# A change to a kernel

A Trainium2 kernel in raw Bass. Each change is traced through the code before it is run; then its result is given, and at the end why.

## The inputs

From the reference program:

~~~python
D_MODEL = 1024
BATCH = 1
SEQ = 512
DEPTH = 1
N_META = 16
BLOCK = 128
N_PAD = BLOCK - N_META
HG_HEADS = 4
HG_DK = 128
HG_DV = 128
HG_WIDTH = HG_HEADS * HG_DK
AT_QHEADS = 8
AT_KVHEADS = 2
AT_GROUP = AT_QHEADS // AT_KVHEADS
AT_HDIM = 64
AT_WIDTH = AT_QHEADS * AT_HDIM
AT_KV_WIDTH = AT_KVHEADS * AT_HDIM
WINDOW = 128
IN_COLS = 4 * HG_WIDTH + AT_WIDTH + 2 * AT_KV_WIDTH + 2 * D_MODEL
PK_HEADS = 8
N_KEYS = 128
N_EXPERTS = N_KEYS * N_KEYS
D_QUERY = 256
D_HALF = D_QUERY // 2
TOPK = 16
TOK_BLOCK = 256
EPS = 1e-6
kernel_name = "hybrid_hgrn2_swa_sink_peer_block"
_drawn_inputs = setup_inputs
def setup_inputs(seed: int = 0) -> dict:
    key = jax.random.key(seed)
    ks = jax.random.split(key, 17)
    f32 = jnp.float32
    nrm = lambda k, shape, s: jax.random.normal(k, shape, f32) * s
    return {
        "x": nrm(ks[0], (BATCH, SEQ, D_MODEL), 1.0),
        "meta_tokens": nrm(ks[1], (N_META, D_MODEL), 1.0),
        "mix_norm_g": 1.0 + nrm(ks[2], (DEPTH, D_MODEL), 0.02),
        "w_in": nrm(ks[3], (DEPTH, D_MODEL, IN_COLS), D_MODEL ** -0.5),
        "b_gate": nrm(ks[4], (DEPTH, 2 * D_MODEL), 0.02),
        "hg_lb_logits": nrm(ks[5], (DEPTH + 1, HG_WIDTH), 0.1),
        "hg_norm_g": 1.0 + nrm(ks[6], (DEPTH, HG_HEADS * HG_DV), 0.02),
        "attn_sinks": nrm(ks[7], (DEPTH, AT_QHEADS), 0.5),
        "w_branch_hg": nrm(ks[8], (DEPTH, HG_HEADS * HG_DV, D_MODEL), (HG_HEADS * HG_DV) ** -0.5),
        "w_branch_attn": nrm(ks[9], (DEPTH, AT_WIDTH, D_MODEL), AT_WIDTH ** -0.5),
        "w_out": nrm(ks[10], (DEPTH, D_MODEL, D_MODEL), D_MODEL ** -0.5),
        "ffn_norm_g": 1.0 + nrm(ks[11], (DEPTH, D_MODEL), 0.02),
        "peer_w_q": nrm(ks[12], (DEPTH, D_MODEL, PK_HEADS * D_QUERY), D_MODEL ** -0.5),
        "peer_subkeys": nrm(ks[13], (DEPTH, PK_HEADS, 2, N_KEYS, D_HALF), D_HALF ** -0.5),
        "peer_u": nrm(ks[14], (DEPTH, N_EXPERTS, D_MODEL), D_MODEL ** -0.5),
        "peer_v": nrm(ks[15], (DEPTH, N_EXPERTS, D_MODEL), 0.5),
        "final_norm_g": 1.0 + nrm(ks[16], (D_MODEL,), 0.02),
    }
def setup_inputs(seed=0):
    import zlib
    import numpy as np
    out = dict(_drawn_inputs(seed))
    spreads = {}
    factors = {'b_gate': 4.14, 'hg_norm_g': 2.715, 'attn_sinks': 61.629, 'final_norm_g': 8.19}
    for name, (base, spread) in spreads.items():
        noise = np.random.default_rng([zlib.crc32(name.encode()), seed]).standard_normal(out[name].shape)
        drawn = base * np.exp(spread * noise) if base else spread * noise
        out[name] = __import__('jax').numpy.asarray(drawn.astype(out[name].dtype))
    for name, factor in factors.items():
        out[name] = (out[name] * factor).astype(out[name].dtype)
    return out
~~~

## The kernel

This version passes the check below. Parts that the changes do not touch are left out, as marked.

~~~python
from contextlib import ExitStack
import concourse.bass as bass
from concourse import mybir
F32 = mybir.dt.float32
F32R = mybir.dt.float32r
U32 = mybir.dt.uint32
BF16 = mybir.dt.bfloat16
ALU = mybir.AluOpType
ACT = mybir.ActivationFunctionType
AX_X = mybir.AxisListType.X
P = 128
D = 1024
# ... lines 13 to 15 left out
META = 16
LEN = META + TOK
# ... lines 18 to 26 left out
BAND = 2 * P
KEYS = BAND + META
CUR = P + META
KEY_ROW = (TOK // P) * CUR
# ... lines 31 to 56 left out
BATCH = 8
PB = GT // BATCH
EXTRA = GT
XP = EXTRA // GT
UCOLS = DENSE - EXTRA
UP = UCOLS // GT
QUAD = P // GT
PIECES = [*range(XP, NPIECE), *range(XP)]
NBATCH = DENSE // BATCH
NMAIN = UCOLS // BATCH
XBATCH = NBATCH - NMAIN
FILL = (5, 5, 6)
GROUP = len(FILL)
U_TOP = 20
LAG = 56
NGROUP = NMAIN // GROUP
U_FILL = 2 * NGROUP + 1
LOOPED = 4
U_AFTER = LAG - U_TOP - U_FILL
NPAIR = NK - LAG
assert NMAIN % GROUP == 2 and U_TOP % 2 == 0 and NPAIR % 2 == 0
SUMS_POS, SUMS_I, SUMS_J = U_TOP - 6, U_TOP - 5, U_TOP - 3
U_BY_POOL = LAG - 4
G_FIRST = 12
ITEMS = 2 * P
SLOTS = 4
ITEMS_FIRST = SLOTS
DOTS = 32
FIN_LOAD = NK - 13
FIN_AT = NK - 6
GATES_TURN = 24
GATES_HG = 24
GATES_MID = 8
GATES_AHEAD = 3
GATES_AT = 256
# ... lines 92 to 99 stand in the diff
SQUARES_FIRST = 3
SCAN_AT = 9
WARM = 9
PER = P // CH
assert GATES_TURN + TT * GATES_HG + GATES_MID + GATES_AT == N_GATE * 3 * DC
EARLY = 2 * P
FIRST, SECOND, REST = slice(0, EARLY), slice(EARLY, 2 * EARLY), slice(2 * EARLY, D)
SLOT = (0, 2, 4, 6, 1, 3, 5, 7)
YROW = 544
SINGLE_TURNS = 3
WROW = 1088
NEAR = 32
SPLIT = (("hi", "hi"), ("hi", "lo"), ("lo", "hi"))
def need(eng, semaphore, value):
    if not (isinstance(value, int) and value <= 0):
        eng.wait_ge(semaphore, value)
def pair_done(p):
    return p + 1 + p // 4
def meta_done(tt):
    return 5 * tt + 5
def gates_before(n):
    return GATES_TURN + TT * GATES_HG + GATES_MID + min(GATES_AT, GATES_AT * n // (HEADS + 1))
def gate_blocks_done(first, last):
    return range(first // (3 * DC), last // (3 * DC))
def items_before(m):
    paired = ITEMS_FIRST + (45 * min(m, NPAIR) + 15) // 16
    return min(ITEMS, paired + max(m - NPAIR, 0))
def extra_before(batch):
    return min(EXTRA, 4 * batch // 5)
def batch_tokens(batch):
    return (EXTRA + batch * BATCH) % DENSE
class Chain:
    def __init__(self, eng, sem):
        self.eng, self.sem, self.count = eng, sem, 0
    def mark(self, ins):
# ... lines 135 to 141 left out
def build(nc, xT, x, params, sinks, ffn_g, final_g, wstream, uT, u, v, gates_dram, acc_dram, out):
    ctx = ExitStack()
    with ctx:
        BASE = 16512
        def at(name, shape, dt, offset):
            return nc.alloc_sbuf_tensor_at(name, shape, dt, offset=BASE + offset)
        def sem(name):
            return ctx.enter_context(nc.semaphore(name))
        C, A, B, Z, G0, RING, E, X = 0, 8192, 41984, 58880, 104960, 137728, 163328, 180224
        ident = at("ident", [P, P], F32, C)
        ones = at("ones", [P, P], F32, C + 512)
        iota = at("iota", [P, P], F32, C + 1024)
        bandmask = at("bandmask", [P, KEYS], F32, C + 1536)
        chunkmask = at("chunkmask", [P, CH], F32, C + 2624)
        par = at("par", [P, 36], F32, C + 2752)
        sink = at("sink", [P, AQ], F32, C + 2944)
        eps = at("eps", [P, 1], F32, C + 2976)
        lbw = at("lbw", [P, 6, HH], F32, C + 3008)
        rowstat = at("rowstat", [P, 3, TT], F32, C + 3104)
        atstat = at("atstat", [P, 3, 2], F32, C + 3168)
        ecol = at("ecol", [P, HH, NCH], F32, C + 3200)
        sd = at("sd", [P, LEN], F32, C + 3456)
        rstd = at("rstd", [P, LEN], F32, C + 5568)
        Y_END = A + 64 + 2 * DC * YROW * 4
        mix_g, hg_g = par[:, 0:8], par[:, 8:12]
        lb_logits = par[:, 12:20].rearrange("p (r h) -> p r h", r=2)
        b_gate = par[:, 20:36]
        y = {k: at("y" + k, [P, DC, YROW], F32R, A + 64 + i * DC * YROW * 4) for i, k in enumerate(("hi", "lo"))}
        xt = at("xt", [P, DC, LEN], F32, E)
        xsq = at("xsq", [P, DC, LEN], F32, G0)
        zm = at("zm", [P, Z_META, LEN], F32, Z)
        zr = at("zr", [P, Z_REST, TOK], F32, Z + Z_META * LEN * 4)
        f_z, v_z, ak_z, av_z = zm[:, 0:4], zm[:, 4:8], zm[:, 8], zm[:, 9]
        q_z, og_z, aq_z = zr[:, 0:4], zr[:, 4:8], zr[:, 8:12]
        gates = at("gates", [P, N_GATE, TOK], F32, G0)
        raw = at("raw", [P, 2, D], F32, RING)
        w = {k: at("w" + k, [P, 2, WROW], F32R, RING + 8192 + i * WROW * 8) for i, k in enumerate(("hi", "lo"))}
        wz = {k: at("wz" + k, [P, 2, 2, WROW // 2], F32R, RING + 8192 + i * WROW * 8 + 128) for i, k in enumerate(("hi", "lo"))}
        decay = at("decay", [P, HH, LEN], F32, Y_END)
        inv = at("inv", [P, HH, LEN], F32, X)
        starts = at("starts", [P, HH, LEN], F32, X)
        kk = at("kk", [P, HH, LEN], F32, E)
        qi = at("qi", [P, HH, TOK], F32, E + 8448)
        knat = at("knat", [P, TT, 512], F32, Z)
        vnat = at("vnat", [P, TT, 512], F32, X + 12544)
        vmeta = at("vmeta", [CH, 512], F32, X + 20736)
        avmeta = at("avmeta", [P, P], F32R, X + 30144)
        key_hi = at("key_hi", [P, 2, KEY_ROW], F32R, Y_END + HH * LEN * 4)
        key_lo = [at("key_lo0", [P, KEY_ROW], F32R, Y_END + HH * LEN * 4 + 8 * KEY_ROW),
                  at("key_lo1", [P, KEY_ROW], F32R, X + 22784)]
# ... lines 192 to 203 stand in the diff
        within = at("within", [P, 2, HH, P], F32, X + 8448)
        o_nat = at("o_nat", [P, 512], F32, C + 3456)
        o_sq = at("o_sq", [P, PER, P], F32, X + 26048)
        o_stat = at("o_stat", [P, 3, NCH], F32, C + 7680)
        o_hg = at("o_hg", [P, HH, TOK], F32, Y_END)
        osig = at("osig", [P, HH, TOK], F32, Z + 8448)
        ohg = {k: at("ohg" + k, [P, HH, TOK], F32R, Z + i * 8192) for i, k in enumerate(("hi", "lo"))}
        oat = {k: at("oat" + k, [P, 4, TOK], F32R, E + i * 8192) for i, k in enumerate(("hi", "lo"))}
        m = {k: at("m" + k, [P, DC, TOK], F32R, A + i * 16384) for i, k in enumerate(("hi", "lo"))}
        mtmp = at("mtmp", [P, 2, 2, TOK], F32, B)
        held = {c: {k: at(f"held{c}{k}", [P, D], F32R, o + i * 4096) for i, k in enumerate(("hi", "lo"))}
                for c, o in zip(HELD, (B, B + 8192, E + 36864))}
        acc = at("acc", [P, TT, D], F32, Z + Z_META * LEN * 4 + 8192)
        ynat = at("ynat", [P, TT, D], F32, E)
        ffn_row = at("ffn_row", [P, D], F32, E + 32768)
        ysq = at("ysq", [P, 2, D], F32, A)
        hT = {k: at("hT" + k, [P, DC, TOK], F32R, G0 + i * 16384) for i, k in enumerate(("hi", "lo"))}
        keyparts = at("keyparts", [P, 2, RS, NK], F32R, E + 16384)
        keys = {"hi": keyparts[:, 0], "lo": keyparts[:, 1]}
        halfscore = at("halfscore", [P, 2, TT, 2, NK], F32, 60416 + 8 * UCOLS * 4)
        q2 = {k: at("q2" + k, [P, 2, TOK], F32R, A + i * 4096) for i, k in enumerate(("hi", "lo"))}
        score = at("score", [P, 2, TT, NK], F32, A + 8192)
        scut = at("scut", [P, 2, TT, NK], F32, A + 12288)
        top_v = at("top_v", [P, TT, RS, TOP], F32, A + 16384)
        top_i = at("top_i", [P, TT, RS, TOP], U32, A + 20480)
        top_f = at("top_f", [P, TT, RS, TOP], F32, A + 24576)
        step_f = at("step_f", [P, TT, RS, TOP], F32, A + 28672)
        cand = at("cand", [P, TT * RH, CAND], F32, A + 32768)
        ccut = at("ccut", [P, TT * RH, CAND], F32, A + 39168)
        best = at("best", [P, TT, RH, TOP], F32, E + 4096)
        pos_u = at("pos_u", [P, TT * RH, TOP], U32, E + 6144)
        ei = at("ei", [P, TT, RH, TOP], F32, E + 8192)
        picks = TT * RH * TOP
        steps = [at("steps0", [P, 14, picks], F32R, A), at("steps1", [P, 8, picks], F32R, A + 32768),
                 at("steps2", [P, 8, picks], F32R, E + 16384)]
        below = at("below", [P, 8, picks], F32R, E + 32768)
        clip = at("clip", [P, picks], F32R, A + 49152)
        identr = at("identr", [P, P], F32R, C + 4480)
# ... lines 242 to 244 left out
        gidx = at("gidx", [P, P], U32, C + 3456)
        dots = at("dots", [P, P], F32, C + 3968)
        pick_w = at("pick_w", [P, P], F32, C + 4480)
        col_g = at("col_g", [P, DENSE], F32, C + 4992)
        hot_w = at("hot_w", [P, 2, 2, BATCH // 2, NK, 2], BF16, 52224)
        hot_l = at("hot_l", [P, 2, 2, BATCH // 2, NK, 2], BF16, E + 4096)
        lanes = at("lanes", [P, NK, 2], BF16, C + 1536)
        ident_w = at("ident_w", [P, P], BF16, C + 2560)
        tab_ji = at("tab_ji", [P, 2, TT - 1, P], BF16, E + 10240)
        tab_g = at("tab_g", [P, 3, TT - 1, P], BF16, E + 4096)
        tab_x = at("tab_x", [EXTRA, 3, P], BF16, C + 4992)
# ... lines 256 to 261 left out
        act3 = [at(f"act3_{i}", [P, UCOLS], F32, o) for i, o in enumerate((C + 6528, E + 12288, E + 14848, 58880))]
        act4 = at("act4", [P, 2 * DC, TOK], F32, G0)
        gidx_x = at("gidx_x", [P, EXTRA], U32, C + 7936)
        dots_x = at("dots_x", [P, EXTRA], F32, C + 8064)
# ... lines 266 to 304 left out
        ps = ctx.enter_context(nc.psum_tensor("ps", [P, 8, 512], F32))
        vec, poo = sem("vec"), sem("poo")
        names = """g_first key_split key_ok query_hi query_ok ones_ok par_in sink_in acc_in fin_in consts early_in early_in1 mid_in mid_in1 early_hi early_lo xsq_ok xadd_ok xsum_ok sd_ok rstd_ok z_copied gate_copied yhi_ok y_ok w_hi w_lo w_used z_out
            gate_out lb_exp lb_max f_sig og_sig turned_ok upd_mm state_ok wsc_mm within_ok
            o_mm o_sum osd_ok on_ok ot_mm gate_sig ohg_f ohg_hi ohg_ok asc_mm amax aexp anorm atr_mm atr_out apv_mm
# ... lines 310 to 314 left out
        S = {n: sem(n) for n in names.split()}
# ... lines 316 to 331 left out
        def key_step(c, a):
            return step_f[:].rearrange("p t (h c) a -> p t h c a", c=2)[:, :, :, c, a:a + 1].to_broadcast([P, TT, RH, TOP])
        @block.sync
        def _(sp):
# ... lines 336 to 350 left out
            sp.dma_start(sink[:], sinks.to_broadcast([P, AQ])).then_inc(S["sink_in"], 16)
# ... lines 352 to 368 left out
            def next_v(m):
                need(sp, S["v_lo"], m - 1)
                sp.dma_start(vraw[:, m % 2, :], v[m * P:(m + 1) * P]).then_inc(v_in[m % 2], 16)
            def next_gates(g, half):
                need(sp, S["prod_ok"], (g - 1) * GRP)
# ... lines 374 to 398 left out
            for m in range(NK):
# ... lines 400 to 412 left out
                if m == FIN_LOAD:
                    sp.wait_ge(S["u_mm"], NK)
                    sp.wait_ge(S["prod_ok"], LAG + HOLE_STORES[-1] + 1)
                    sp.dma_start(fin_g[:], final_g.to_broadcast([P, D])).then_inc(S["fin_in"], 16)
# ... lines 417 to 423 left out
        def _(pool):
# ... lines 425 to 428 left out
            pool.memset(ident[:], 0.0)
# ... lines 430 to 432 left out
            chain.done(pool.affine_select(out=ident[:], in_=ident[:], compare_op=ALU.not_equal, fill=1.0,
# ... lines 434 to 436 left out
            chain.done(pool.affine_select(out=bandmask[:, CUR:KEYS], in_=bandmask[:, CUR:KEYS], compare_op=ALU.is_ge,
# ... lines 438 to 445 left out
                pool.tensor_tensor(dst["lo"], raw[:, k, :], dst["hi"].bitcast(F32), ALU.subtract).then_inc(S["w_lo"], 1)
            def spread_lo(n, k):
                pool.wait_ge(S["w_hi"], n + 1)
                pool.tensor_tensor(spaced(k, "lo"), loaded(k), spaced(k, "hi").bitcast(F32), ALU.subtract).then_inc(S["w_lo"], 1)
# ... lines 450 to 452 left out
            def scale_block(own, copied, count, ok):
                pool.wait_ge(S[copied], count)
                scale = rstd[:, LEN - own.shape[-1]:LEN].unsqueeze(1)
# ... lines 456 to 465 left out
            for k in range(4):
# ... lines 467 to 470 left out
                pool.tensor_tensor(own, own, rstd[:].unsqueeze(1), ALU.mult).then_inc(S["z_out"], 1)
# ... lines 472 to 478 left out
            for t in range(2):
                spread_lo(T_GATE + t + 2, t % 2)
                scale_block(gates[:, t:t + 1], "gate_copied", t + 1, "gate_out")
                keys_lo(t)
            scale_blocks(T_GATE + 2, T_BRANCH - 2, gates, T_GATE, "gate_copied", "gate_out")
            for t in range(N_GATE - 2, N_GATE):
                split_lo(T_GATE + t + 2, t % 2, slot(t % 2))
                scale_block(gates[:, t:t + 1], "gate_copied", t + 1, "gate_out")
# ... lines 487 to 492 left out
            def score_sum(r):
                pool.wait_ge(S["s_half"], r + 1)
                need(pool, S["s_used"], r - 1)
# ... lines 496 to 502 left out
            def u_split(n, rows_done=0):
                pool.wait_ge(S["u_hi"], n + 1)
                need(pool, S["item_ok"], rows_done)
                pool.tensor_tensor(u_weights("lo", n, False), uraw[:, n % 2, :], u_weights("hi", n, False).bitcast(F32),
                                   ALU.subtract).then_inc(S["u_lo"], 1)
            def gather_x(q):
                need(pool, S["item_ok"], q - SLOTS + 1)
# ... lines 510 to 516 left out
            for n in range(2, U_TOP + 1):
# ... lines 518 to 524 left out
                if n == 10:
                    pool.tensor_copy(lanes[:], iota[:].unsqueeze(2).to_broadcast([P, NK, 2]))
                    pool.tensor_copy(ident_w[:], ident[:]).then_inc(S["lanes_ok"], 1)
# ... lines 528 to 535 left out
            def gather(q):
                n = EXTRA + q
                need(pool, S["item_ok"], n - SLOTS + 1)
# ... lines 539 to 544 left out
            for f in range(U_BY_POOL - U_TOP - 1):
                while ahead < EXTRA + SLOTS and ahead - SLOTS < extra_before(min(NMAIN, f // 2 * GROUP + f % 2 + 1)):
                    if ahead < EXTRA:
                        gather_x(ahead)
                    else:
                        need(pool, S["gidx_ok"], EXTRA + 1 - ahead)
# ... lines 551 to 562 left out
        def _(act):
            def split_hi(n, k, dst=None):
                act.wait_ge(w_in[k], (n - k) * 8 + 16)
                if not isinstance(n, int) or n < T_OUT + HELD[0]:
                    need(act, S["w_used"], n - 1)
# ... lines 568 to 606 left out
            act.activation(spans(sd[:]), ps[:, 6:8, 0:SPAN], ACT.Sqrt, bias=eps[:], scale=1.0 / D).then_inc(S["sd_ok"], 1)
            act.wait_ge(S["lb_max"], 1)
            act.activation(lbw[:, 3:5], lbw[:, 1:3], ACT.Exp).then_inc(S["lb_exp"], 1)
# ... lines 610 to 622 left out
            def gate_out(t):
                act.wait_ge(S["w_used"], T_GATE + t + 1)
                act.activation(gates[:, t, :], ps[:, 2 + t % 2, :], ACT.Copy).then_inc(S["gate_copied"], 1)
                split_hi(T_GATE + t + 2, t % 2)
# ... lines 627 to 633 left out
            def keys_hi(s):
                act.wait_ge(S["z_out"], 14)
                kv = head_rows(s)
                own = ak_z[kv, META:LEN].rearrange("p (i x) -> p i x", x=P)
                first = ak_z[kv, 0:META].unsqueeze(1).to_broadcast([HD, TT, META])
                for half in range(2):
                    dst = key_raw[head_rows(half), s].rearrange("p (i x) -> p i x", x=CUR)
                    act.activation(dst[:, :, META:CUR], own, ACT.Copy)
                    act.activation(dst[:, :, 0:META], first, ACT.Copy).then_inc(S["key_split"], 1)
                act.wait_ge(S["key_split"], 3 * s + 2)
                act.activation(key_hi[:, s], key_raw[:, s], ACT.Copy).then_inc(S["key_split"], 1)
            z_tiles(14, 16, zr, 10, False)
            keys_hi(0)
            z_tiles(16, 18, zr, 10, False)
            keys_hi(1)
            z_tiles(18, N_Z, zr, 10, False)
            def queries_hi(tt):
                need(act, S["asc_mm"], 4 * (tt - 1))
                for s in range(2):
                    kv = head_rows(s)
                    act.activation(query[kv, tt % 2, s], aq_z[kv, :, tt * P:(tt + 1) * P], ACT.Copy).then_inc(S["query_hi"], 1)
            for t in gate_blocks_done(0, GATES_TURN):
                gate_out(t)
            act.wait_ge(S["turned_ok"], 1)
            act.wait_ge(S["z_out"], N_Z)
            act.activation(osig[:], og_z, ACT.Sigmoid).then_inc(S["og_sig"], 1)
            for tt in range(TT):
                act.wait_ge(S["o_mm"], (tt + 1) * P // CH)
                for r in range(PER):
                    c = tt * PER + r
                    act.activation(o_sq[:, r, :], ps[:, tt % 2, r * P:(r + 1) * P], ACT.Square,
                                   accum_out=o_stat[:, 0, c:c + 1]).then_inc(S["o_sum"], 1)
                own = slice(tt * PER, (tt + 1) * PER)
                act.wait_ge(S["o_sum"], (tt + 1) * PER)
                act.activation(o_stat[:, 1, own], o_stat[:, 0, own], ACT.Sqrt, bias=eps[:], scale=1.0 / P
                               ).then_inc(S["osd_ok"], 1)
                for t in gate_blocks_done(GATES_TURN + tt * GATES_HG, GATES_TURN + (tt + 1) * GATES_HG):
                    gate_out(t)
                if tt == TT - 2:
                    act.wait_ge(S["wsc_mm"], TT)
                    queries_hi(0)
                    queries_hi(1)
# ... lines 676 to 684 stand in the diff
                act.wait_ge(S["atr_mm"], p + 1)
                need(act, S["apv_mm"], p // 4)
                act.activation(atpT[:, p % 4, :, lo:BAND], ps[:, 4:6, lo:BAND], ACT.Copy).then_inc(S["atr_out"], 1)
            def meta_hi(tt):
                for at_row in (0, 4 * META):
                    ins = act.activation(atpTm[at_row:at_row + 2 * META].rearrange("p c t -> p (c t)"), ps[0:2 * META, tt % 2, :], ACT.Copy)
                ins.then_inc(S["atr_out"], 1)
            def attention_hi(tt):
                act.wait_ge(S["apv_mm"], tt + 1)
                act.activation(oat["hi"][:, :, tt * P:(tt + 1) * P],
                               ps[:, tt % 2, :].rearrange("p (c t) -> p c t", c=4), ACT.Copy).then_inc(S["oat_hi"], 1)
            for i in range(HEADS + 1):
                if i >= 5 and i % 4 == 1:
                    attention_hi(i // 4 - 1)
                if i and i % 4 == 0:
                    turned(i - 1)
                    meta_hi(i // 4 - 1)
                if i < HEADS:
# ... lines 703 to 718 stand in the diff
                    act.activation(gates[:, t, :], gates[:, t, :], ACT.Sigmoid, bias=b_gate[:, t:t + 1]
                                   ).then_inc(S["gate_sig"], 1)
            for c in range(2):
                gate_sigmoids(c)
            act.wait_ge(S["asc_mm"], HEADS)
            act.dma_start(ffn_row[:], ffn_g.to_broadcast([P, D])).then_inc(S["ffn_in"], 16)
            for c in range(DC):
                split_hi(T_BRANCH + c + 2, c % 2)
                if c < TT:
                    act.dma_start(acc[:, c, :], x[c * P:(c + 1) * P, :]).then_inc(S["acc_in"], 16)
                if c + 2 < DC:
                    gate_sigmoids(c + 2)
                act.wait_ge(S["br_f"], c + 1)
                act.activation(m["hi"][:, c, :], mtmp[:, c % 2, 0, :], ACT.Copy).then_inc(S["m_hi"], 1)
            def split_keys(k):
                split_hi(T_KEYS + k, k, keys["hi"][:, k * RH:(k + 1) * RH, :].rearrange("p r n -> p (r n)"))
            def mean_square(tt):
                act.wait_ge(S["acc_ok"], 2 * tt + 2)
                act.activation(ysq[:, tt % 2, :], acc[:, tt, :], ACT.Square,
                               accum_out=rowstat[:, 0, tt:tt + 1]).then_inc(S["ss_ok"], 1)
                act.wait_ge(S["ss_ok"], tt + 1)
                act.activation(rowstat[:, 1, tt:tt + 1], rowstat[:, 0, tt:tt + 1], ACT.Sqrt, bias=eps[:],
                               scale=1.0 / D).then_inc(S["ysd_ok"], 1)
            def turned_hi(tt):
                for n in (2 * tt, 2 * tt + 1):
                    act.wait_ge(S["ht_mm"], n + 1)
                    act.activation(turned_hT("hi", n), ps[:, n, :].rearrange("p (c t) -> p c t", c=4), ACT.Copy
                                   ).then_inc(S["ht_hi"], 1)
            for c in range(2, DC):
                if c == HELD[0]:
                    act.wait_ge(S["m_ok"], DC)
                split_hi(T_OUT + c, c % 2, held[c]["hi"][:] if c in HELD else None)
            act.activation(rowstat[:, 1, 0:1], eps[:], ACT.Sqrt)
            split_keys(0)
# ... lines 753 to 769 left out
            def u_split(n, k):
# ... lines 771 to 774 left out
                need(act, S["u_mm"], n - 1)
                act.activation(u_weights("hi", n, n >= LAG), u_raw(n, k), ACT.Copy).then_inc(S["u_hi"], 1)
            for n in range(RS + 1):
# ... lines 778 to 780 left out
                if n < RS:
                    act.wait_ge(S["w_used"], T_KEYS + n + 1)
                    need(act, S["s_mm"], n - 1)
# ... lines 784 to 786 left out
                if n >= 1:
                    act.wait_ge(S["s_mm"], n)
                    need(act, S["s_out"], n - 2)
# ... lines 790 to 806 left out
            def spread(tt):
                act.wait_ge(S["fss_ok"], tt + 1)
                act.activation(rowstat[:, 1, tt:tt + 1], rowstat[:, 0, tt:tt + 1], ACT.Sqrt, bias=eps[:],
                               scale=1.0 / D).then_inc(S["fsd_ok"], 1)
            def v_split(m):
                act.wait_ge(v_in[m % 2], m // 2 * 16 + 16)
                need(act, S["v_mm"], m - 1)
                act.activation(vw["hi"][:, m % 2, :], vraw[:, m % 2, :], ACT.Copy).then_inc(S["v_hi"], 1)
            def weight_hi(m):
                act.wait_ge(S["prod_ok"], m + 1)
                need(act, S["v_mm"], m - 1)
                act.activation(act_w["hi"][:, m % 2, :], prod[:, m % 2, :], ACT.Copy).then_inc(S["aw_hi"], 1)
            for n in range(U_TOP):
# ... lines 820 to 822 left out
                if n == 13:
                    act.wait_ge(S["soft"], 1)
                    act.activation(gate[:], gate[:], ACT.Exp).then_inc(S["soft_exp"], 1)
# ... lines 826 to 838 left out
            def gates_out(batch):
                o, s = batch // PB, batch % PB
                c = PIECES[o]
                for q in range(2):
                    act.wait_ge(S["g_mm"], 2 * batch + q + 1)
                    if s == q == 0:
                        need(act, g_store[o % 2], o // 2 * 16)
# ... lines 846 to 907 left out
            for j, stat in enumerate((rowstat[:, 0, TT - 1:TT], atstat[:, 0, 0:1])):
# ... lines 909 to 913 left out
            act.activation(rowstat[:, 1, TT - 1:TT], atstat[:, 0, 0:1], ACT.Sqrt, bias=atstat[:, 1, 0:1], scale=1.0 / D
# ... lines 915 to 921 left out
        def _(dve):
# ... lines 923 to 925 left out
                dve.tensor_tensor(w["lo"][:, k, own], raw[:, k, own], w["hi"][:, k, own].bitcast(F32), ALU.subtract
                                  ).then_inc(S[ready], 1)
# ... lines 928 to 930 left out
                dve.scalar_tensor_tensor(out=y["lo"][:, SLOT[c], 0:LEN], in0=xt[:, c, :], scalar=mix_g[:, c:c + 1],
                                         in1=y["hi"][:, SLOT[c], 0:LEN].bitcast(F32), op0=ALU.mult, op1=ALU.subtract
                                         ).then_inc(S["y_ok"], 1)
# ... lines 934 to 947 left out
            for c in range(1, DC):
                if c == SQUARES_FIRST:
                    dve.wait_ge(S["w_hi"], 3)
                    dve.tensor_tensor(spaced(0, "lo"), loaded(0), spaced(0, "hi").bitcast(F32), ALU.subtract
                                      ).then_inc(S["w_lo"], 1)
                dve.wait_ge(S["xsq_ok"], c + 1)
                need(dve, S["xadd_ok"], c - 1)
# ... lines 955 to 982 left out
            at_mid = lambda ap: chunks(ap)[:, :, HALF - 1:HALF].to_broadcast([P, NCH, HALF])
            dve.wait_ge(S["z_out"], 8)
            chain.done(dve.tensor_tensor(q_z, q_z, decay[:, :, META:LEN], ALU.mult))
            for h in range(HH):
                part = chunks(q_z[:, h, :])[:, :, 0:HALF]
                ins = dve.tensor_tensor(part, part, at_mid(inv[:, h, META:LEN]), ALU.mult)
            chain.done(ins)
            chain.done(dve.tensor_tensor(kk[:], kk[:], inv[:], ALU.mult))
            for h in range(HH):
                part = chunks(kk[:, h, META:LEN])[:, :, 0:HALF]
                ins = dve.tensor_tensor(part, part, at_mid(decay[:, h, META:LEN]), ALU.mult)
# ... lines 994 to 998 left out
            for h in range(HH):
                ins = dve.tensor_tensor(chunks(qi[:, h, :]), chunks(q_z[:, h, :]),
                                        ecol[:, h, :].unsqueeze(2).to_broadcast([P, NCH, CH]), ALU.mult)
            dve.wait_ge(S["z_out"], 14)
            chain.done(dve.memset(avm[:], 0.0))
            for s in range(2):
                kv = slice(s * HD, (s + 1) * HD)
                ins = dve.tensor_copy(avm[kv, s * META:(s + 1) * META], av_z[kv, 0:META])
            chain.done(ins)
            quarter = lambda k: slice(k * CH, (k + 1) * CH)
            for p in range(QUARTERS):
                for z, nat, meta in ((kk, knat, kmeta), (v_z, vnat, vmeta)):
                    for q in range(QUARTERS):
                        by_tile = z[quarter(p), :, META:LEN].rearrange("d h (t x) -> d h t x", x=P)[:, :, :, quarter(q)]
# ... lines 1013 to 1024 left out
            for p in range(QUARTERS):
                for q in range(QUARTERS):
                    by_tile = av_z[quarter(p), META:LEN].rearrange("d (t x) -> d t x", x=P)[:, :, quarter(q)]
# ... lines 1028 to 1031 left out
            def natural(tt):
# ... lines 1033 to 1035 left out
                dve.tensor_tensor(o_nat[:].rearrange("p (c e) -> p c e", c=PER),
                                  ps[:, tt % 2, :].rearrange("p (c e) -> p c e", c=PER),
                                  o_stat[:, 2, own].unsqueeze(2).to_broadcast([P, PER, P]), ALU.mult
# ... lines 1039 to 1051 left out
            for c in range(NCH):
                if c * CH % P == 0:
                    tt = c * CH // P
                    dve.wait_ge(S["wsc_mm"], tt + 1)
                    need(dve, S["o_mm"], (tt - 1) * P // CH)
                    for r in range(PER):
                        own = slice(r * CH, (r + 1) * CH)
                        ins = dve.tensor_tensor(within[own, tt % 2, :, own],
                                                ps[own, tt % 2, 0:HH * CH].rearrange("p (h t) -> p h t", h=HH),
                                                chunkmask[own].unsqueeze(1).to_broadcast([CH, HH, CH]), ALU.mult)
                    ins.then_inc(S["within_ok"], 1)
                if c < NCH - 1:
                    dve.wait_ge(S["upd_mm"], c // PER + 2)
                    dve.wait_ge(S["state_ok"], c + 1)
                    need(dve, S["o_mm"], c - 2)
                    for h in range(HH):
                        head = slice(h * P, (h + 1) * P)
                        ins = dve.scalar_tensor_tensor(out=state[:, (c + 1) % 4, head], in0=state[:, c % 4, head],
                                                       scalar=ecol[:, h, c:c + 1], in1=ps[:, 4 + c % PER, head],
                                                       op0=ALU.mult, op1=ALU.add)
                    ins.then_inc(S["state_ok"], 1)
                if c == PER - 1:
                    dve.wait_ge(S["og_sig"], 1)
                    for h in range(HH):
                        ins = dve.scalar_tensor_tensor(out=og_z[:, h, :], in0=og_z[:, h, :], scalar=hg_g[:, h:h + 1],
                                                       in1=osig[:, h, :], op0=ALU.mult, op1=ALU.mult)
                    chain.done(ins)
                if c >= PER and c % PER == 1:
                    natural(c // PER - 1)
                if c >= PER and c % PER == 2:
                    gated(c // PER - 1)
                if c == NCH - 1:
                    for s in range(2):
                        queries_lo(0, s)
            def logits(p):
                lo, c = P if p < 4 else 0, p % 4
                dve.wait_ge(S["asc_mm"], p + 1)
                if p == 0:
                    dve.wait_ge(S["sink_in"], 16)
                need(dve, S["aexp"], 2 * p)
                if p == 0:
                    dve.tensor_copy(atsc[:, :, :, KEYS], sink[:].rearrange("p (s c) -> p c s", s=2))
                chain.done(dve.scalar_tensor_tensor(out=atsc[:, c, :, lo:KEYS], in0=ps[:, 6:8, lo:KEYS], scalar=HD ** -0.5,
                                                    in1=bandmask[:, lo:KEYS].unsqueeze(1).to_broadcast([P, 2, KEYS - lo]),
                                                    op0=ALU.mult, op1=ALU.add))
                dve.tensor_reduce(atstat[:, 0, :], atsc[:, c, :, lo:KEYS + 1], AX_X, ALU.max,
                                  negate=True).then_inc(S["amax"], 1)
            def normalise(p):
                lo = P if p < 4 else 0
# ... lines 1101 to 1109 stand in the diff
                for at_row in (2 * META, 6 * META):
                    ins = dve.tensor_tensor(atpTm[at_row:at_row + 2 * META].rearrange("p c t -> p (c t)"), ps[0:2 * META, tt % 2, :],
                                            atpTm[0:2 * META].rearrange("p c t -> p (c t)").bitcast(F32), ALU.subtract)
                ins.then_inc(S["anorm"], 1)
            def attention_lo(tt):
                own = slice(tt * P, (tt + 1) * P)
                dve.wait_ge(S["oat_hi"], tt + 1)
                dve.tensor_tensor(oat["lo"][:, :, own], ps[:, tt % 2, :].rearrange("p (c t) -> p c t", c=4),
                                  oat["hi"][:, :, own].bitcast(F32), ALU.subtract).then_inc(S["oat_ok"], 1)
            dve.wait_ge(S["consts"], 1)
            for i in range(HEADS):
                logits(i)
                if i == 0:
                    natural(TT - 1)
# ... lines 1124 to 1129 stand in the diff
                    attention_lo(i // 4 - 1)
                if i in HG_LO:
                    h = HG_LO.index(i)
# ... lines 1133 to 1139 stand in the diff
            for c in range(DC):
                s = c % 2
                dve.wait_ge(S["w_used"], T_BRANCH + c + 1)
                need(dve, S["m_ok"], c - 1)
                dve.wait_ge(S["gate_sig"], 2 * (c + 1))
                dve.tensor_tensor(mtmp[:, s, 0, :], gates[:, c, :], ps[:, 2 * s, :], ALU.mult)
                chain.done(dve.tensor_tensor(mtmp[:, s, 1, :], gates[:, DC + c, :], ps[:, 2 * s + 1, :], ALU.mult))
                dve.tensor_tensor(mtmp[:, s, 0, :], mtmp[:, s, 0, :], mtmp[:, s, 1, :], ALU.add).then_inc(S["br_f"], 1)
                dve.wait_ge(S["m_hi"], c + 1)
                dve.tensor_tensor(m["lo"][:, c, :], mtmp[:, s, 0, :], m["hi"][:, c, :].bitcast(F32),
                                  ALU.subtract).then_inc(S["m_ok"], 1)
            dve.wait_ge(S["w_lo"], T_OUT + HELD[0] - 1)
            for c in range(HELD[0] - 1, DC):
                hi, lo = (held[c][p][:] for p in ("hi", "lo")) if c in HELD else (w[p][:, c % 2, 0:D] for p in ("hi", "lo"))
                dve.wait_ge(S["w_hi"], T_OUT + c + 1)
                dve.tensor_tensor(lo, raw[:, c % 2, :], hi.bitcast(F32), ALU.subtract).then_inc(S["w_lo"], 1)
            dve.wait_ge(S["acc_in"], 16 * TT)
            dve.wait_ge(S["ffn_in"], 16)
            def turned_lo(tt):
                for n in (2 * tt, 2 * tt + 1):
                    dve.wait_ge(S["ht_hi"], n + 1)
                    dve.tensor_tensor(turned_hT("lo", n), ps[:, n, :].rearrange("p (c t) -> p c t", c=4),
                                      turned_hT("hi", n).bitcast(F32), ALU.subtract).then_inc(S["ht_ok"], 1)
            for tt in range(TT):
                for n in (2 * tt, 2 * tt + 1):
                    if n < 2 * TT - 1:
                        dve.wait_ge(S["acc_mm"], n + 1)
                    else:
                        dve.wait_ge(S["w_used"], T_OUT + DC)
                    own = acc[:, n // 2, n % 2 * 512:(n % 2 + 1) * 512]
                    dve.tensor_tensor(own, own, ps[:, n, :], ALU.add).then_inc(S["acc_ok"], 1)
                dve.wait_ge(S["ysd_ok"], tt + 1)
                chain.done(dve.reciprocal(rowstat[:, 2, tt:tt + 1], rowstat[:, 1, tt:tt + 1]))
                dve.scalar_tensor_tensor(out=ynat[:, tt, :], in0=acc[:, tt, :], scalar=rowstat[:, 2, tt:tt + 1],
                                         in1=ffn_row[:], op0=ALU.mult, op1=ALU.mult).then_inc(S["ynat_ok"], 1)
# ... lines 1175 to 1198 left out
                    dve.tensor_tensor(q2["lo"][:, n % 2, :], ps[:, n % 2, :], q2["hi"][:, n % 2, :].bitcast(F32),
                                      ALU.subtract).then_inc(S["q_ok"], 1)
# ... lines 1201 to 1204 left out
            while a < TOP:
# ... lines 1206 to 1208 left out
                ins = dve.tensor_tensor(dst, tv[:, :, 0, a:a + same].unsqueeze(3).to_broadcast([P, TT * RH, same, wide]),
                                        tv[:, :, 1, 0:wide].unsqueeze(2).to_broadcast([P, TT * RH, same, wide]), ALU.add)
# ... lines 1211 to 1230 left out
            dve.tensor_tensor(gs, bests, bests[:, :, 0:1].to_broadcast([P, TT * RH, TOP]), ALU.subtract).then_inc(S["soft"], 1)
# ... lines 1232 to 1234 left out
            dve.tensor_copy(identr[:], ident[:])
# ... lines 1236 to 1249 left out
            dve.tensor_tensor(gs, gs, tot[:, 1, :].unsqueeze(2).to_broadcast([P, TT * RH, TOP]),
# ... lines 1251 to 1276 left out
                dve.tensor_tensor(u_weights("lo", n, n >= LAG), u_raw(n, n % 2), u_weights("hi", n, n >= LAG).bitcast(F32),
                                  ALU.subtract).then_inc(S["u_lo"], 1)
            def v_split(m):
                dve.wait_ge(S["v_hi"], m + 1)
                dve.tensor_tensor(vw["lo"][:, m % 2, :], vraw[:, m % 2, :], vw["hi"][:, m % 2, :].bitcast(F32),
                                  ALU.subtract).then_inc(S["v_lo"], 1)
            def weigh(m):
# ... lines 1284 to 1289 left out
                need(dve, S["aw_ok"], m - 1)
# ... lines 1291 to 1296 left out
                dve.tensor_tensor(act_w["lo"][:, m % 2, :], prod[:, m % 2, :], act_w["hi"][:, m % 2, :].bitcast(F32),
                                  ALU.subtract).then_inc(S["aw_ok"], 1)
# ... lines 1299 to 1338 left out
            def over_rows(words_):
                return words_.rearrange("p (q r) -> p q r", r=2).unsqueeze(2).to_broadcast([P, BATCH // 2, NK, 2])
            every = lanes[:].unsqueeze(1).to_broadcast([P, BATCH // 2, NK, 2])
            def hots(batch):
# ... lines 1343 to 1346 left out
                need(dve, S["g_mm"], 2 * (batch - 1))
# ... lines 1348 to 1416 left out
            dve.tensor_scalar(atstat[:, 1, 0:1], rowstat[:, 0, TT - 1:TT], 1.0 / D, EPS, ALU.mult, ALU.add
# ... lines 1418 to 1421 left out
        def _(pe):
# ... lines 1423 to 1428 left out
            def project(k, rhs, dst):
                for c in range(DC):
                    if rhs is y:
                        ins = three(dst, {part: z_weights(k, part, c) for part in wz}, parts(y, SLOT[c], slice(META, LEN)),
# ... lines 1433 to 1443 left out
            def z_pair(it, meta):
                for k in range(2):
                    pe.wait_ge(S["w_hi"], it * 2 + (k + 1))
                    need(pe, S["z_copied"], it * 2 + (k - 1))
                    order = [(c, "hi", b) for c in range(DC) for b in ("hi", "lo")] + [(c, "lo", "hi") for c in range(DC)]
                    for i, (c, a, b) in enumerate(order):
                        if i == 2 * DC:
                            pe.wait_ge(S["w_lo"], it * 2 + (k + 1))
                        for n in range(2 if meta else 1):
                            own, dst = (halves[n], ps[:, 4 * k + n, 0:SPAN]) if meta else (slice(META, LEN), ps[:, 4 * k, :])
# ... lines 1454 to 1505 left out
            def gate_products(first, last):
                for i in range(first, last):
                    t, c, (a, b) = i // (3 * DC), i // 3 % DC, SPLIT[i % 3]
                    if i % (3 * DC) == 0:
                        pe.wait_ge(S["w_lo"], T_GATE + t + 1)
                        need(pe, S["gate_copied"], t - 1)
                    ins = pe.matmul(ps[:, 2 + t % 2, :], z_weights(t % 2, a, c), y[b][:, SLOT[c], META:LEN],
# ... lines 1513 to 1530 left out
            def within_scores(tt):
                need(pe, S["ohg_f"], tt - 1)
                for h in range(HH):
                    for cc in range(tt * PER, (tt + 1) * PER):
                        ins = pe.matmul(ps[rows(cc), tt % 2, h * CH:(h + 1) * CH],
                                        kk[:, h, META + cc * CH:META + (cc + 1) * CH], q_z[:, h, chunk(cc)],
# ... lines 1537 to 1551 left out
            def turn_outputs(tt):
                pe.wait_ge(S["on_ok"], tt + 1)
                for r in range(PER):
                    own = slice(r * P, (r + 1) * P)
                    ins = pe.transpose(ps[:, tt % 2, own], o_nat[:, own], ident[:])
                ins.then_inc(S["ot_mm"], 1)
            for h in range(HH):
                head = slice(h * P, (h + 1) * P)
                ins = pe.matmul(ps[:, 4, head], kmeta[0:META, head], vmeta[0:META, head], start=True, stop=True)
# ... lines 1561 to 1567 left out
                gate_products(gates_at + ahead, gates_at + GATES_HG // 2)
                pe.wait_ge(S["within_ok"], tt + 1)
                within_products(tt)
                outputs(tt * PER)
                outputs(tt * PER + 1)
                if tt:
                    turn_outputs(tt - 1)
                gate_products(gates_at + GATES_HG // 2, gates_at + GATES_HG)
                if tt + 1 < TT:
                    within_scores(tt + 1)
                outputs(tt * PER + 2)
                outputs(tt * PER + 3)
            def scores(p):
                tt, c = p // 4, p % 4
                need(pe, S["amax"], p)
                pe.wait_ge(S["key_ok"], 2)
                pe.wait_ge(S["query_ok"], 2 * (tt + 1))
                lo, first = (0, META + (tt - 1) * CUR) if tt else (P, 0)
                last = first + KEYS - lo
                for s in range(2):
                    pe.matmul(ps[:, 6 + s, lo:KEYS], query[:, tt % 2, s, c, :], key_hi[:, s, first:last], start=True, stop=False)
                    ins = pe.matmul(ps[:, 6 + s, lo:KEYS], query[:, tt % 2, s, c, :], key_lo[s][:, first:last],
                                    start=False, stop=True)
                ins.then_inc(S["asc_mm"], 1)
            pe.wait_ge(S["state_ok"], NCH)
            pe.wait_ge(S["z_out"], N_Z)
            scores(0)
            gate_products(GATES_TURN + TT * GATES_HG, GATES_TURN + TT * GATES_HG + GATES_MID)
            turn_outputs(TT - 1)
            def turn(p):
                tt, c = p // 4, p % 4
                pe.wait_ge(S["anorm"], pair_done(p))
                need(pe, S["atr_out"], pair_done(p - 1) if p else 0)
                if c == 0:
                    pe.wait_ge(S["ohg_f"], TT - 1 + min(tt, 1))
# ... lines 1603 to 1610 stand in the diff
                pe.wait_ge(S["anorm"], meta_done(tt))
                if tt == 0:
                    pe.wait_ge(S["turned_ok"], 2)
                pe.matmul(ps[:, tt % 2, :], avmeta[:], atpTm[:].rearrange("p c t -> p (c t)"), start=True, stop=False)
                heads = [(s, slice(s * HD, (s + 1) * HD)) for s in range(2)]
                for block_, own in ((tt - 1, slice(0, P)), (tt, slice(P, BAND))):
                    if block_ < 0:
                        continue
                    for s, kv in heads:
                        ins = pe.matmul(ps[kv, tt % 2, :], avnat[:, block_, kv], atpT[:, :, s, own], start=False, stop=block_ == tt)
                ins.then_inc(S["apv_mm"], 1)
            for i in range(HEADS + 1):
                if i:
                    turn(i - 1)
                first, last = gates_before(i), gates_before(i + 1)
                gate_products(first, (first + last) // 2)
                if i + 1 < HEADS:
                    scores(i + 1)
                gate_products((first + last) // 2, last)
                if i and i % 4 == 0:
                    values(i // 4 - 1)
            pe.wait_ge(S["ohg_ok"], HH)
            pe.wait_ge(S["oat_ok"], TT - 1)
            for c in range(DC):
                pe.wait_ge(S["w_hi" if c else "w_lo"], T_BRANCH + c + 1)
                need(pe, S["br_f"], c - 1)
                if c == 1:
                    pe.wait_ge(S["gate_copied"], N_GATE)
                s = c % 2
                order = [(side, q, a, b) for side in range(2) for q in range(4) for a, b in SPLIT]
                if c:
                    order = [(side, q, "hi", b) for side in range(2) for q in range(4) for b in ("hi", "lo")]
                    order += [(side, q, "lo", "hi") for side in range(2) for q in range(4)]
                for i, (side, q, a, b) in enumerate(order):
                    if c == 0 and (side, q, a, b) == (1, 0, *SPLIT[0]):
# ... lines 1646 to 1679 left out
            def turn_ynat(tt):
                pe.wait_ge(S["ynat_ok"], tt + 1)
                for c in range(DC):
                    ins = pe.transpose(ps[:, 2 * tt + c // 4, c % 4 * P:(c % 4 + 1) * P],
                                       ynat[:, tt, c * P:(c + 1) * P], ident[:])
# ... lines 1685 to 1720 left out
            def u_product(n, k, i, far=False):
                a, b, c = U_ORDER[i]
                if i == 0:
                    pe.wait_ge(S["u_hi"], n + 1)
                    need(pe, S["gelu_ok"], n - 1)
# ... lines 1726 to 1734 left out
            for n in range(RS + 1):
                if n < 2:
                    early_queries(n, 1).then_inc(S["w_used"], 1)
                elif n < RS:
                    pe.wait_ge(S["w_hi"], T_WQ + n + 1)
                    need(pe, S["q_ok"], n - 1)
# ... lines 1741 to 1748 left out
                if n >= 1:
                    r = n - 1
                    pe.wait_ge(S["q_ok"], n)
                    need(pe, S["s_half"], r - 1)
# ... lines 1753 to 1791 left out
            def gate_batch(batch, own):
                pe.wait_ge(S["hot_ok"], batch + 1)
                for q in range(2):
                    bank = 4 + own % 2 * 2 + q
                    need(pe, S["g_out"], 2 * batch + (q - 3))
# ... lines 1797 to 1840 left out
            def v_block_for_sum(m, k):
# ... lines 1842 to 1845 left out
                for j in rest:
                    if j == t - 1:
                        need(pe, S["sum_ok"], t)
# ... lines 1849 to 1954 left out
~~~

## The check

Each version is built for the chip and then run in the instruction-level simulator with its race detector on. The run must end, and the outputs must be finite and agree with the reference within bounds. A version can fail by a data race, a semaphore race, a deadlock, NaN or inf, wrong values, a read of memory that it has not written, or a refusal by the build. The simulator fills memory that was never written with NaN and refuses most reads of bytes that still belong to an earlier tile.

## Change 1, to the kernel above

~~~diff
--- before.py
+++ after.py
@@ -92,8 +92,9 @@
 HEADS = TT * AQ // 2
 HD_AT = 2
 QUERY_HI = {3: 2, 7: 3}
-QUERY_LO = {1: (1, 0), 2: (1, 1), 5: (2, 0), 6: (2, 1), 9: (3, 0), 10: (3, 1)}
-HG_LO = (7, 11, 14, 15)
+QUERY_LO = {1: (1, 0), 2: (1, 1), 4: (2, 0), 6: (2, 1), 8: (3, 0), 10: (3, 1)}
+HG_LO = (3, 7, 11, 14)
+GATES_SOON = 8
 QUARTERS = 4
 SPAN = LEN // 2
 XSUM_AT = 6
@@ -192,12 +193,12 @@
         key_raw = at("key_raw", [P, 2, KEY_ROW], F32, G0 + 24576)
         query = at("query", [P, 2, 2, 4, P], F32R, Z + Z_META * LEN * 4)
         avm = at("avm", [P, 2 * META], F32, C + 7936)
-        atpm = at("atpm", [P, 2, META], F32, C + 8064)
+        atpm = at("atpm", [P, 2, 2, META], F32, C + 7936)
         kmeta = at("kmeta", [CH, 512], F32, X + 26048)
         avnat = at("avnat", [P, TT, P], F32, X + 28096)
         atsc = at("atsc", [P, 4, 2, 2 * CUR], F32, X)
-        atp = at("atp", [P, 2, 2 * CUR], F32, X + 64 * CUR)
-        atpT = at("atpT", [P, 4, 2, BAND], F32, X + 80 * CUR)
+        atp = at("atp", [P, 2, 2, 2 * CUR], F32, X + 64 * CUR)
+        atpT = at("atpT", [P, 4, 2, BAND], F32, X + 96 * CUR)
         atpTm = at("atpTm", [P, 4, P], F32R, Z + 9 * LEN * 4)
         avT = at("avT", [2 * META, P], F32, X + 30656)
         state = at("state", [P, 4, 512], F32, X)
@@ -676,9 +677,9 @@
             def exponentials(p):
                 lo = P if p < 4 else 0
                 act.wait_ge(S["amax"], p + 1)
-                need(act, S["atr_mm"], p)
+                need(act, S["atr_mm"], p - 1)
                 for s in range(2):
-                    act.activation(atp[:, s, lo:KEYS + 1], atsc[:, p % 4, s, lo:KEYS + 1], ACT.Exp, bias=atstat[:, 0, s:s + 1],
+                    act.activation(atp[:, p % 2, s, lo:KEYS + 1], atsc[:, p % 4, s, lo:KEYS + 1], ACT.Exp, bias=atstat[:, 0, s:s + 1],
                                    accum_out=atstat[:, 1, s:s + 1]).then_inc(S["aexp"], 1)
             def turned(p):
                 lo = P if p < 4 else 0
@@ -703,16 +704,21 @@
                     exponentials(i)
                 if i % 4:
                     turned(i - 1)
+                if i:
+                    for t in gate_blocks_done(gates_before(i - 1) + GATES_SOON, gates_before(i)):
+                        gate_out(t)
                 if i in QUERY_HI:
                     queries_hi(QUERY_HI[i])
                 if i == HEADS:
                     attention_hi(TT - 1)
-                for t in gate_blocks_done(gates_before(i), gates_before(i + 1)):
+                for t in gate_blocks_done(gates_before(i), gates_before(i) + GATES_SOON):
                     gate_out(t)
                 if HD_AT <= i < HD_AT + 2 * HH and (i - HD_AT) % 2 == 0:
                     h = (i - HD_AT) // 2
                     act.wait_ge(S["ohg_f"], TT)
                     act.activation(ohg["hi"][:, h, :], o_hg[:, h, :], ACT.Copy).then_inc(S["ohg_hi"], 1)
+            for t in gate_blocks_done(gates_before(HEADS) + GATES_SOON, gates_before(HEADS + 1)):
+                gate_out(t)
             def gate_sigmoids(c):
                 for t in (c, DC + c):
                     act.wait_ge(S["gate_out"], t + 1)
@@ -1101,9 +1107,9 @@
                 dve.wait_ge(S["aexp"], 2 * (p + 1))
                 chain.done(dve.reciprocal(atstat[:, 2, :], atstat[:, 1, :]))
                 for s in range(2):
-                    own = atp[:, s, :].rearrange("p (b x) -> p b x", x=CUR)[:, lo // P:2, 0:P]
+                    own = atp[:, p % 2, s, :].rearrange("p (b x) -> p b x", x=CUR)[:, lo // P:2, 0:P]
                     dve.tensor_scalar(own, own, atstat[:, 2, s:s + 1], None, ALU.mult)
-                dve.tensor_tensor(atpm[:], atp[:, :, P:CUR], atstat[:, 2, :].unsqueeze(2).to_broadcast([P, 2, META]),
+                dve.tensor_tensor(atpm[:, p % 2], atp[:, p % 2, :, P:CUR], atstat[:, 2, :].unsqueeze(2).to_broadcast([P, 2, META]),
                                   ALU.mult).then_inc(S["anorm"], 1)
             def meta_lo(tt):
                 dve.wait_ge(S["atr_out"], meta_done(tt))
@@ -1124,6 +1130,7 @@
                     gated(TT - 1)
                 if i and i % 4 == 0:
                     meta_lo(i // 4 - 1)
+                normalise(i)
                 if i in QUERY_LO:
                     queries_lo(*QUERY_LO[i])
                 if i >= 5 and i % 4 == 1:
@@ -1133,7 +1140,6 @@
                     dve.wait_ge(S["ohg_hi"], h + 1)
                     dve.tensor_tensor(ohg["lo"][:, h, :], o_hg[:, h, :], ohg["hi"][:, h, :].bitcast(F32),
                                       ALU.subtract).then_inc(S["ohg_ok"], 1)
-                normalise(i)
             meta_lo(TT - 1)
             attention_lo(TT - 1)
             dve.wait_ge(S["ohg_ok"], HH)
@@ -1603,8 +1609,8 @@
                     need(pe, S["oat_ok"], tt - 1)
                 for s in range(2):
                     for q in range(0 if p >= 4 else 1, 2):
-                        pe.transpose(ps[:, 4 + s, q * P:(q + 1) * P], atp[:, s, q * CUR:q * CUR + P], ident[:])
-                pe.transpose(ps[0:2 * META, tt % 2, c * P:(c + 1) * P], atpm[:].rearrange("p s m -> p (s m)"), ident[:]
+                        pe.transpose(ps[:, 4 + s, q * P:(q + 1) * P], atp[:, p % 2, s, q * CUR:q * CUR + P], ident[:])
+                pe.transpose(ps[0:2 * META, tt % 2, c * P:(c + 1) * P], atpm[:, p % 2].rearrange("p s m -> p (s m)"), ident[:]
                              ).then_inc(S["atr_mm"], 1)
             def values(tt):
                 pe.wait_ge(S["atr_out"], meta_done(tt))
~~~

### Trace

1. The diff, hunk by hunk.
   - Constants: `QUERY_LO` moves (2,0) from turn 5 to 4 and (3,0) from 9 to 8; `HG_LO` becomes (3, 7, 11, 14); `GATES_SOON = 8` is new.
   - SBUF: `atpm` gains a two-slot axis and moves to C+7936, `atp` gains a two-slot axis, `atpT` moves to X+96*CUR.
   - ACT `exponentials`: writes slot `p % 2`, waits `atr_mm` for p-1 instead of p.
   - ACT loop: gate blocks are drained in two parts, the late part one turn later; a tail loop is added.
   - DVE `normalise`: slot indices; its call moves up, right after `meta_lo`.
   - PE `turn`: reads slot `p % 2` of `atp` and `atpm`.

2. Values: TOK = 512, TT = 4, HEADS = 16, CUR = 144, KEYS = 272, DC = 8. PER is 4, because `o_sq` and the banks hold four chunks. Semaphores used include `atr_mm`, `aexp`, `amax`, `anorm`, `atr_out`, `gate_copied`, `query_ok`, `ohg_hi`, `apv_mm`.

3. Addresses. `atp` is 2·2·288·4 = 4608 bytes, X+9216 to X+13824, and 96·144 = 13824, so `atpT` starts exactly there. `atpT` is 4·2·256·4 = 8192, ending at X+22016. `key_lo[1]` begins at X+22784 and is clear. `atsc` ends at X+9216. `atpm` is 256 bytes, C+7936 to C+8192, and A is 8192, so it ends at the boundary.

4. New overlaps in X: `within` (X+8448 to 12544), `vnat` (12544 to 20736), `vmeta` (20736 to 22784). Can PE still be reading them? `exponentials(0)` waits `amax` 1, which follows `dve.wait_ge(S["asc_mm"], p + 1)`. `scores(0)` is issued on PE after the chunk loop with its `outputs` and `within_products`. The Trainium skill's TensorE page says matmuls start and complete in program order, so the increment on `scores(0)` covers every earlier matmul reader. Writers of those buffers are earlier and fed those matmuls. Closed.

5. `atpm` over `avm` (C+7936 to 8064). `avm` is written by DVE (`memset`, then `tensor_copy`, with `chain.done`). Its reader is in lines left out; `avT` is [32, 128], which would suit a block transpose among the DVE `quarter` loops, but that line is not printed. The first write to `atpm` is `normalise(0)`, after `logits(0)` on DVE, thus after `asc_mm` 1 and all earlier PE work. A DVE reader precedes it on the same queue and is covered by the `chain.done` waits in `logits(0)` and `normalise(0)`; a PE reader placed before `scores(0)` has completed. Nothing printed reads `avm` later. `values(0)` reads `avmeta` at X+30144, a separate buffer. No failure shown.

6. Later tenants. `ffn_row` at E+32768 = X+15872 lies inside `atpT`. Its DMA is issued by ACT after the loop, and ACT has passed `attention_hi(TT - 1)`, which waits `apv_mm` 4, so `values(3)` has read `atpT`. The held buffer at E+36864 = X+19968 now also touches `atpT`'s tail; ACT writes its hi half later still. `gidx_x` at C+7936 belongs to a much later stage.

7. Slot reuse of `atp`. Trip p=0 and p=1: the `need` values are -1 and 0, both skipped; the slots are fresh. Trip p=2: wait `atr_mm` 1, that is `turn(0)`, which read slot 0. Trip p=15: wait 14, so `turn(13)` has read slot 1. The increment sits on the last transpose of `turn`, and PE completes in order. `normalise(p-2)` also touched the slot, but `turn(p-2)` waited for its `anorm`. `atpm[:, p % 2]`: `normalise(p)` waits `aexp` 2(p+1), behind that same `atr_mm` wait.

8. `atstat` stays single. Does the weaker wait let `exponentials(p)` overwrite `atstat[:, 1]` before `normalise(p-1)` reads it? `exponentials(p)` waits `amax` p+1, raised by `logits(p)`, which follows `normalise(p-1)` on DVE; there the reader is `chain.done(dve.reciprocal(...))`, and the `scalar_tensor_tensor` of `logits(p)` is under `chain.done` too, before the reduce that raises `amax`. Row 0 is rewritten by that reduce only after `need(dve, S["aexp"], 2 * p)`. Row 2 is DVE only. Ordered.

9. `anorm` counts. Per turn the sequence is still `meta_lo` (if any), then `normalise(i)`, so `pair_done(p)` = p+1+p//4 and `meta_done(tt)` = 5tt+5 keep their meaning: `turn(4)` wants 6, which is normalises 0 to 4 plus `meta_lo(0)`.

10. Gate coverage. `gates_before(n)` = 128+15n up to n=16, and 384 at 17. Ends of blocks 5 to 15 are 144, 168, …, 384. Turn 1 early (143 to 151): block 5. Block 6 (168) is late in 158..173, drained at ACT turn 3. Block 7 early at 4; 8 late, at 6; 9 at 7; 10 at 9; 11 late, at 11; 12 at 12; 13 late, at 14; 14 early at 15; 15 in the tail loop. Every block occurs once, in order.

11. Does a delayed copy deadlock PE? PE starts block t at product 24t and needs `gate_copied` t-1.
    - Block 8 starts at 192, PE turn 4, and needs block 6, copied at ACT turn 3 after `turned(2)`, which needs PE turn 3.
    - Block 10 starts at 240, PE turn 7, and needs block 8, at ACT turn 6 after `turned(5)` (PE turn 6).
    - Block 13 at 312, PE turn 12, needs block 11, ACT turn 11.
    - Block 15 at 360, PE turn 15, needs block 13, ACT turn 14 after `turned(13)` (PE turn 14).

    The others are drained earlier. `split_hi(T_GATE + t + 2)` runs inside the same `gate_out`, and Pool's lo halves follow from it. Block 15's copy comes after `attention_hi(3)`, which waits `values(3)`; PE needs that copy only at `c == 1` of the branches.

12. DVE order. `normalise(i)` now precedes `queries_lo`. `scores(4)` at PE turn 3 needs `query_ok` 4, given at DVE turn 2 after `aexp` 6; `exponentials(2)` needs only `turn(0)`, PE turn 1. `scores(8)` at PE turn 7 needs 6, given at DVE turn 6, whose `exponentials(6)` needs `turn(4)`, PE turn 5. `scores(12)` at PE turn 11 needs 8, from DVE turn 10. At turn 5, `exponentials(5)` stands behind `attention_hi(0)`, which waits `values(0)`, PE turn 4; that needs `meta_lo(0)`, which is before `normalise(4)`. `turn(8)` needs `oat_ok` 1, from DVE turn 5. No cycle.

13. Earlier `queries_lo(2, 0)` at DVE turn 4: the slot's old readers are scores 0 to 3, and `logits(4)` waited `asc_mm` 5; `queries_hi(2)` ran at ACT turn 3, before `exponentials(4)`, whose `aexp` was just awaited. At turn 8, `logits(8)` waited 9. The internal waits of `queries_lo` are left out.

14. Earlier `HG_LO`: h = 0..3 is made on ACT at turns 2, 4, 6, 8 and used at 3, 7, 11, 14. The destination Z+8192 upward held `osig` and `v_z`, whose printed readers are finished DVE work. `ohg_hi` is behind `ohg_f` 4. Safe.

15. Operands. `atp[:, p % 2, s, :]` is 288 wide and splits as 2×144; `atpm[:, p % 2]` flattens to 32 columns. Columns 128 to 272 are written for p < 4, and `q` starts at 1 there. All reads are written first.

16. Weighing: no fault was found. The riskiest new access is `exponentials(p)` writing `atp` while `turn(p-1)` may still be reading; the slot index and `need(act, S["atr_mm"], p - 1)` close it. The unseen reader of `avm` leaves a small doubt. A pass is expected.

Verdict before the run: it passes the check (chance of passing: 88 in 100).

### Result

The version passed the check. It also gave the right result on a Trainium2 chip.

## Why change 1 passed

A near version failed with a data race:

~~~text
RaceCondition: Single-core race (core 0)
WRITE(atpm_90) without proper synchronization with prior op READ(atpm_90) which is PE instruction #1205, but this WRITE is only synchronized with PE instructions through #1194.
Prior Instruction I-9635 :  PE Matmult out=[dt.float32@ps_set:[[4096, 32], [1, 128]]] in=[dt.float32@ident_49_set:[[128, 128], [1, 128]], dt.float32@atpm_90_set:[[32, 128], [1, 32]]] start_tensor_calc=True stop_tensor_calc=True is_transpose=True tile_size=(128, 32) tile_position=(0, 0)  update:S[atr_mm]++1
[cut]
~~~

From that version to this one:

~~~diff
--- before.py
+++ after.py
@@ -194,5 +194,5 @@
         query = at("query", [P, 2, 2, 4, P], F32R, Z + Z_META * LEN * 4)
         avm = at("avm", [P, 2 * META], F32, C + 7936)
-        atpm = at("atpm", [P, 2, META], F32, C + 8064)
+        atpm = at("atpm", [P, 2, 2, META], F32, C + 7936)
         kmeta = at("kmeta", [CH, 512], F32, X + 26048)
         avnat = at("avnat", [P, TT, P], F32, X + 28096)
@@ -1110,5 +1110,5 @@
                     own = atp[:, p % 2, s, :].rearrange("p (b x) -> p b x", x=CUR)[:, lo // P:2, 0:P]
                     dve.tensor_scalar(own, own, atstat[:, 2, s:s + 1], None, ALU.mult)
-                dve.tensor_tensor(atpm[:], atp[:, p % 2, :, P:CUR], atstat[:, 2, :].unsqueeze(2).to_broadcast([P, 2, META]),
+                dve.tensor_tensor(atpm[:, p % 2], atp[:, p % 2, :, P:CUR], atstat[:, 2, :].unsqueeze(2).to_broadcast([P, 2, META]),
                                   ALU.mult).then_inc(S["anorm"], 1)
             def meta_lo(tt):
@@ -1611,5 +1611,5 @@
                     for q in range(0 if p >= 4 else 1, 2):
                         pe.transpose(ps[:, 4 + s, q * P:(q + 1) * P], atp[:, p % 2, s, q * CUR:q * CUR + P], ident[:])
-                pe.transpose(ps[0:2 * META, tt % 2, c * P:(c + 1) * P], atpm[:].rearrange("p s m -> p (s m)"), ident[:]
+                pe.transpose(ps[0:2 * META, tt % 2, c * P:(c + 1) * P], atpm[:, p % 2].rearrange("p s m -> p (s m)"), ident[:]
                              ).then_inc(S["atr_mm"], 1)
             def values(tt):
~~~

The easiest place to break is `atpm`. `exponentials(p)` now waits only `need(act, S["atr_mm"], p - 1)`, so it may run while `turn(p-1)` still reads its operands. `normalise(p)` waits only `aexp` 2(p+1), and therefore inherits that weaker order: unless p is a multiple of 4, where `turned(p - 1)` comes before `exponentials(p)`, just `turn(p-2)` is known to be done. Its last write goes to `atpm`.

The near version already indexed `atp[:, p % 2, ...]` but kept one `atpm[:]`. The message reports a WRITE of `atpm_90` against PE instruction #1205, a transpose reading `atpm_90` and raising `atr_mm`, with order known only through #1194. The printed part of the message does not name the writer; the only write of `atpm` in the printed code is the `tensor_tensor` in `normalise`, one turn ahead of the transpose in `turn`.

The passing version writes `atpm[:, p % 2]` and reads `atpm[:, p % 2].rearrange("p s m -> p (s m)")`. The previous user of a slot is then `turn(p-2)`, whose last transpose raises `atr_mm` to p-1, exactly the value awaited.

The deciding rule comes from the message and the code: a write must be ordered after the earlier read of the same bytes.

The two slots together need 256 bytes, C+7936 to C+8192, and the first of them lies on `avm`. `normalise(0)` follows `logits(0)`, which waits `asc_mm` 1. The PE page's in-order completion then covers any PE reader of `avm` issued before `scores(0)`.

The trace in hindsight. Step 7 decided it: its counts (waits 1 at p=2, 14 at p=15) cover both `atp` and `atpm`. Step 16 ranks the `atp` write as riskiest; the near run shows the `atpm` write in `normalise`, which step 7 closed in one sentence, failing without its slots.

Step 4 is false in "New overlaps in X: `within`": the old `atp`, X+9216 to X+11520, already lay inside `within`, X+8448 to X+12544. Among the three buffers named there, the newly overlapping pairs are `atp` with `vnat` and `atpT` with `vmeta`.

Step 5 rested on left-out lines for the reader of `avm`, and step 13 for the waits in `queries_lo`. The pass settles both for the simulator's check.

To carry over. When a wait is relaxed by one turn because a buffer was given two slots, check every other buffer whose reuse that wait also ordered, here `atpm` written by `normalise`, and give it the same slots or its own wait, unless another wait still orders it, as `amax` does for `atstat`.
